# A change to a kernel

A Trainium2 kernel in Tile. Each change is traced through the code before it is run; then its result is given, and at the end why.

## The inputs

From the reference program:

~~~python
D_MODEL = 1024
BATCH = 1
SEQ = 256
DEPTH = 2
BRANCH_WIDTH = 512
N_BRANCHES = 3
SWA_Q_HEADS = 8
SWA_KV_HEADS = 2
SWA_GROUP = SWA_Q_HEADS // SWA_KV_HEADS
SWA_HEAD_DIM = BRANCH_WIDTH // SWA_Q_HEADS
WINDOW = 128
N_BUCKETS = 32
MAX_DISTANCE = 128
CONV_CHANNELS = BRANCH_WIDTH
CONV_WIDTH = 31
MLA_HEADS = 8
MLA_Q_RANK = 256
MLA_KV_RANK = 128
MLA_NOPE_DIM = 64
MLA_ROPE_DIM = 32
MLA_V_DIM = BRANCH_WIDTH // MLA_HEADS
ROPE_THETA = 10000.0
Q_BLOCK = 128
D_FF = 4 * D_MODEL
EPS = 1e-6
NEG_INF = -1e30
IN_SPLIT_SIZES = (
    SWA_Q_HEADS * SWA_HEAD_DIM,
    SWA_KV_HEADS * SWA_HEAD_DIM,
    SWA_KV_HEADS * SWA_HEAD_DIM,
    2 * CONV_CHANNELS,
    MLA_Q_RANK,
    MLA_KV_RANK,
    MLA_ROPE_DIM,
    N_BRANCHES * D_MODEL,
)
IN_COLS = sum(IN_SPLIT_SIZES)
IN_SPLIT_POINTS = tuple(sum(IN_SPLIT_SIZES[: i + 1]) for i in range(len(IN_SPLIT_SIZES) - 1))
GRID_W = 64
CTX_LEN = 256
RET_HEADS = 4
RET_DK = 128
RET_DV = 128
RET_CHUNK = 128
NA_HEADS = 8
def setup_inputs(seed=0):
    out = dict(first_inputs(seed))
    for name, value in second_inputs(seed + 1).items():
        if name != "x":
            out[name + "_2"] = value
    return out
def setup_inputs(seed=0):
    import zlib
    import numpy as np
    out = dict(_drawn_inputs(seed))
    spreads = {}
    factors = {'swa_sinks': 7.705,
     'g_q_norm': 8.0,
     'g_kv_norm': 4.817,
     'b_dw': 2.871,
     'b_conv_ln': 5.753,
     'ctx_2': 3.421,
     'b_mod_2': 5.042,
     'ab_log_decay_2': 28.64,
     'ab_rpb_2': 64.0,
     'pool_scale_2': 5.812,
     'moe_b_r1_2': 40.706,
     'moe_b_r2_2': 46.406}
    for name, (base, spread) in spreads.items():
        noise = np.random.default_rng([zlib.crc32(name.encode()), seed]).standard_normal(out[name].shape)
        drawn = base * np.exp(spread * noise) if base else spread * noise
        out[name] = jnp.asarray(drawn.astype(out[name].dtype))
    for name, factor in factors.items():
        out[name] = (out[name] * factor).astype(out[name].dtype)
    return out
~~~

## The kernel

This version passes the check below. Parts that the changes do not touch are left out, as marked.

~~~python
import math
from contextlib import ExitStack
import numpy as np
import concourse.bass as bass
import concourse.tile as tile
from concourse import mybir
F32 = mybir.dt.float32
F32R = mybir.dt.float32r
BF16 = mybir.dt.bfloat16
U32 = mybir.dt.uint32
I32 = mybir.dt.int32
AF = mybir.ActivationFunctionType
# ... lines 13 to 43 left out
def consts_k():
    return [("ident", np.eye(128)), ("ones", np.ones((128, 128)))]
# ... lines 46 to 144 left out
def host_b(i):
# ... lines 146 to 157 left out
    out["wr"] = np.ascontiguousarray(w.reshape(2, 8, 128, 40).transpose(2, 0, 1, 3)).reshape(128, -1)
# ... lines 159 to 185 left out
def host_a(i):
# ... lines 187 to 212 left out
    out["xT"] = np.ascontiguousarray(np.asarray(i["x"])[0].T.reshape(8, 128, 256).transpose(1, 0, 2))
# ... lines 214 to 232 left out
class K:
# ... lines 234 to 239 left out
    def pool(self, st, name, bufs=1, **kw):
        return st.enter_context(self.tc.tile_pool(name=name, bufs=bufs, reuse_waits="tile", **kw))
# ... lines 242 to 246 left out
    def split(self, raw):
        nc = self.nc
        hi = self.whp.tile([128, 2048], F32R, name="wh")
        nc.scalar.copy(hi, raw)
# ... lines 251 to 259 left out
        nc.tensor.matmul(ps, wh, xh, start=start, stop=False, skip_group_check=True)
        nc.tensor.matmul(ps, wh, xl, start=False, stop=False, skip_group_check=True)
        nc.tensor.matmul(ps, wl, xh, start=False, stop=stop, skip_group_check=True)
    def mmt(self):
        return self.pmm.tile([128, 2, 256], F32, name="mm")
    def smt(self):
        return self.psm.tile([128, 512], F32, name="sm")
# ... lines 267 to 277 left out
    def gproj(self, srcs, x, blocks=4, width=512, kh=4, banks=None, k0=0, last=True):
        nc = self.nc
        banks = banks or [self.mmt() for _ in range(blocks // 2)]
        for s, src in enumerate(srcs):
# ... lines 282 to 285 left out
            for lows in ((0, 1),) if final else ((0,), (1,)):
                for b in range(blocks):
                    for k in range(kh):
                        kk = s * kh + k
                        cs = slice(b * 128, b * 128 + 128)
                        ps = banks[b // 2][:, b % 2, :]
# ... lines 292 to 299 left out
        return banks
    def grows(self, srcs, x):
        nc = self.nc
        banks = [self.mmt().rearrange("p a b -> p (a b)") for _ in range(2)]
        for s, src in enumerate(srcs):
# ... lines 305 to 307 left out
            for b in range(2):
                tk = slice(b * 128, b * 128 + 128)
                for a, w in ((0, wh), (1, wh), (0, wl)):
                    for k in range(4):
                        kk = s * 4 + k
                        nc.tensor.matmul(banks[b], x(a, kk)[:, tk], w[:, k, :], start=(kk == 0 and a == 0 and w is wh),
                                         stop=(kk == 7 and w is wl), skip_group_check=True)
            yield
        return banks
# ... lines 317 to 319 left out
    def split_to(self, src, scale=None, hi=None, lo=None):
        nc = self.nc
        if scale is None:
            nc.scalar.copy(hi, src)
# ... lines 324 to 327 left out
    def rsqrt(self, y, v, w, iters=3):
        nc = self.nc
        a = self.sp.tile([128, w], F32, name=f"rsq{w}")
        nc.vector.tensor_single_scalar(a.bitcast(I32), v.bitcast(I32), 1, op=ALU.logical_shift_right)
        nc.vector.tensor_scalar(y.bitcast(I32), a.bitcast(I32), -1, 0x5F3759DF, op0=ALU.mult, op1=ALU.add)
        for _ in range(iters):
# ... lines 334 to 337 left out
    def s256(self, name, bufs=1):
        return self.sp.tile([128, 256], F32, name=name, bufs=bufs)
    def setup(self):
        nc, t = self.nc, self.t
        self.pmm = self.pool(self.ctx, "pmm", 3, space=PSUM)
        self.pmod = self.pool(self.ctx, "pmod", 1, space=PSUM)
        self.psm = self.pool(self.ctx, "psm", 3, space=PSUM)
        self.pmd = self.pool(self.ctx, "pmd", 1, space=PSUM)
        self.xT = self.cp.tile([128, 8, 256], F32, name="xT")
        for h in range(2):
            nc.sync.dma_start(self.xT[:, 4 * h:4 * h + 4, :], t["xT"][:, 4 * h:4 * h + 4, :])
        ck = self.const(self.cp, consts_k(), "ck", "cK")
        self.ident, self.ones = ck("ident"), ck("ones")
    def open_ab(self):
        st = self.sab = ExitStack()
        self.wp = self.pool(st, "wp", 4)
        self.whp = self.pool(st, "whp", 2)
        self.wlp = self.pool(st, "wlp", 2)
        self.hp = self.pool(st, "hp", 1)
        self.sp = self.pool(st, "sp", 1)
        self.ptp = self.pool(st, "ptp", 3)
    def open_a(self):
        nc, t = self.nc, self.t
        self.sy = ExitStack()
        self.py = self.pool(self.sy, "py", 4, side="right")
        st = self.sa = ExitStack()
        self.pa = self.pool(st, "pa", 1, side="right")
# ... lines 365 to 370 left out
    def a4(self, name, tag, bufs, shape=(128, 4, 256), dt=F32):
# ... lines 372 to 375 left out
        return self.py.tile([128, 4, 256], F32R, name=name, tag="y")
# ... lines 377 to 403 left out
    def t5_bias(self):
        nc, t = self.nc, self.t
        st = ExitStack()
        tp = self.pool(st, "t5", 1, side="right")
# ... lines 408 to 448 left out
        for j in range(6):
            oh = tp.tile([128, 4, 512], BF16, name="oh", bufs=2)
            nc.vector.tensor_scalar(oh, rep[:, :, j * 512:(j + 1) * 512], rel[:, 8:9], None, op0=ALU.is_equal)
            ps = self.smt()
# ... lines 453 to 457 left out
            nc.scalar.copy(ev, ps)
            nc.gpsimd.dma_start(d2[:, :, j * 512:(j + 1) * 512], ev)
        st.close()
# ... lines 461 to 469 left out
    def rms_in(self, gname, l):
# ... lines 471 to 473 left out
        for k in range(8):
            gc = g[:, l * 8 + k:l * 8 + k + 1]
            hi, lo = x(0, k), x(1, k)
            nc.scalar.mul(hi, self.xT[:, k, :], gc)
            nc.vector.scalar_tensor_tensor(lo, self.xT[:, k, :], gc, hi.bitcast(F32), op0=ALU.mult, op1=ALU.subtract)
# ... lines 479 to 487 left out
    def rms_stat(self, r, squares):
        nc = self.nc
        ps = self.smt()
# ... lines 491 to 495 left out
    def square_sum(self, out, part, squares):
        nc = self.nc
        for h in range(4):
            sq = squares((128, 2, 256))
            nc.scalar.activation(sq, self.xT[:, 2 * h:2 * h + 2, :], AF.Square)
# ... lines 501 to 505 left out
        nc.scalar.copy(strips, part)
# ... lines 507 to 509 left out
    def layer_a(self, l):
# ... lines 511 to 517 left out
        first = self.split_ins
# ... lines 519 to 521 left out
        if l == 0:
            self.open_a()
            t5 = self.t5_bias()
            with self.tc.issue_after(first):
                next(t5)
        C, P = self.C, self.P
        rb = self.b2(rinv)
        ua, ug = self.ring("ua"), self.ring("ug")
        for banks, dst in zip(bu, (ua, ug)):
            for b, ps in enumerate(banks):
                mul(dst[:, 2 * b:2 * b + 2, :], ps, rb)
# ... lines 533 to 536 left out
        banks = self.proj([win[l, 2, h] for h in range(2)], xg)
        kT, vT = self.a4("kT", "kT", 1, (128, 256)), self.mp((128, 256))
        mul(kT, banks[0][:, 0, :], rinv)
        mul(vT, banks[0][:, 1, :], rinv)
        ps = self.smt()
        vr = self.sp.tile([128, 2, 128], F32, name="vr")
        for b in range(2):
            nc.tensor.transpose(ps[:, b * 128:(b + 1) * 128], vT[:, b * 128:(b + 1) * 128], self.ident)
        nc.vector.tensor_copy(vr.rearrange("p a b -> p (a b)"), ps[:, 0:256])
        cc = self.ring("cc", (128, 3, 256))
        mul(cc[:, 2, :], banks[1][:, 0, :], rinv)
# ... lines 548 to 550 left out
        mul(kt[64:128, 0, :], banks[1][0:64, 1, :], kr[0:64, :])
        mul(kt[64:128, 1, :], banks[1][64:128, 1, :], kr[64:128, :])
        nc.vector.tensor_add(kf[0][64:128, 0, :], kt[64:128, 0, :], kt[64:128, 1, :])
        ps = self.proj([t["wcq"][l]], xg, blocks=2, width=256, kh=8)[0]
        mul(cc[:, 0:2, :], ps, rb)
# ... lines 556 to 559 left out
        banks = self.proj([win[l, 3, h] for h in range(2)], xg)
        qT = self.a4("qT", "qT", 1)
        for b, ps in enumerate(banks):
            mul(qT[:, 2 * b:2 * b + 2, :], ps, rb)
        if l == 0:
# ... lines 565 to 567 left out
            nc.gpsimd.dma_start(self.wr.rearrange("p l k c -> p (l k c)"), t["wr"])
# ... lines 569 to 573 left out
        def gate(i):
            banks = yield from self.gproj([win[l, 4 + i, h] for h in range(2)], xg)
            g = self.a4("gate", *(("z", 2) if i < 2 else ("gate", 3)))
            for b, ps in enumerate(banks):
                mul(g[:, 2 * b:2 * b + 2, :], ps, rb)
# ... lines 579 to 585 left out
        def branch(n):
            y = ys[n]
            for c in range(2):
                banks = self.proj([t["wbr"][l, 2 * n + c]], lambda part, k: y[part][:, k, :])
                g = gates[2 * n + c]
                for b, ps in enumerate(banks):
# ... lines 592 to 608 left out
        for _ in branch(2):
            pass
        self.through(gate(3))
        for _ in branch(1):
            pass
        for _ in mods:
# ... lines 615 to 619 left out
        for c in range(2):
            banks = self.proj([t["wout"][l, c, h] for h in range(2)], zx)
            for b, ps in enumerate(banks):
                sl = slice(4 * c + 2 * b, 4 * c + 2 * b + 2)
                nc.vector.tensor_add(self.xT[:, sl, :], self.xT[:, sl, :], ps)
        self.dump(f"xm{l}", self.xT)
# ... lines 626 to 631 left out
        self.dump(f"xl{l}", self.xT)
# ... lines 633 to 635 left out
        live = set(range(len(gens)))
# ... lines 637 to 644 left out
    def attend(self, qk, nkeys, scale, bias, sink, pv):
        nc = self.nc
        per = 512 // nkeys
        sm8 = lambda n: self.sp.tile([128, 8], F32, name=n, bufs=2)
        mx, nm, den, rd, es = sm8("mx"), sm8("nm"), sm8("den"), sm8("rd"), sm8("es")
        for g in range(2):
# ... lines 651 to 653 left out
            for hh in range(0, 4, per):
                ps = self.smt()
# ... lines 656 to 665 left out
            nc.vector.tensor_scalar(nm[:, hs], mx[:, hs], -1.0, None, op0=ALU.mult)
            yield
            for i in range(4):
                nc.scalar.activation(pt[:, i, :], pt[:, i, :], AF.Exp, bias=nm[:, h0 + i:h0 + i + 1],
# ... lines 670 to 675 left out
            for kt in range(nkeys // 128):
                ps = self.smt()
                for i in range(4):
                    nc.tensor.transpose(ps[:, i * 128:(i + 1) * 128], pt[:, i, kt * 128:(kt + 1) * 128], self.ident)
                sb = self.ptp.tile([128, 4, 128], F32, name="PT")
                nc.scalar.copy(sb.rearrange("p a b -> p (a b)"), ps)
# ... lines 682 to 685 left out
    def swa(self, l, qT, kT, vr):
        nc, P = self.nc, self.P
        yh, yl = self.ytile("yah"), self.ytile("yal")
        sink = P("sink")[:, l * 8:l * 8 + 8]
        for blk in range(2):
            nk = 128 * (blk + 1)
            k0 = 0 if blk == 0 else 128
            yps = self.pmd.tile([128, 512], F32, name="md")
# ... lines 694 to 696 left out
            def pv(g, sbs):
                for kt, sb in enumerate(sbs):
# ... lines 699 to 706 left out
    def mla_norm(self, l, cc):
# ... lines 708 to 710 left out
        ps = self.smt()
# ... lines 712 to 724 left out
    def mla_prep(self, l, cc):
# ... lines 726 to 732 left out
        for hp in range(4):
            pk = self.smt()
            nc.tensor.matmul(pk[:, 0:256], wkv[:, hp * 128:(hp + 1) * 128], cc[:, 2, :], start=True, stop=True)
            for i in range(2):
                h = hp * 2 + i
                nc.scalar.copy(kf[h // 4][0:64, h % 4, :], pk[i * 64:(i + 1) * 64, 0:256])
# ... lines 739 to 742 left out
        for b in range(2):
            pv = self.smt()
            nc.tensor.matmul(pv, cc[:, 2, b * 128:(b + 1) * 128], wkv[:, 512:1024], start=True, stop=True)
            nc.scalar.copy(vr[:, b, :], pv)
        qf = self.qf = [self.a4("qf0", "qf", 2), self.a4("qf1", "qf", 2)]
        for hp in range(4):
            pq = self.smt()
# ... lines 750 to 755 left out
    def mla(self, l):
        nc, C = self.nc, self.C
        qf, kf, vr = self.qf, self.kf, self.vr
        yh, yl = self.ytile("ych"), self.ytile("ycl")
        for blk in range(2):
            nk = 128 * (blk + 1)
            cm = C("cm1")[:, 128:256] if blk == 0 else C("cm1")
            yps = self.pmd.tile([128, 4, 128], F32, name="md")
            def qk(h):
                return qf[h // 4][:, h % 4, blk * 128:(blk + 1) * 128], kf[h // 4][:, h % 4, 0:nk]
            def pv(g, sbs):
                for i in range(4):
                    h = 4 * g + i
                    for kt, sb in enumerate(sbs):
# ... lines 770 to 791 left out
    def conv_tail(self, l, acc):
        nc, P = self.nc, self.P
        ps = self.smt()
        for c in range(4):
            nc.tensor.matmul(ps[:, 0:256], self.ones, acc[:, c, :], start=(c == 0), stop=(c == 3))
        mu = self.s256("mr")
        nc.vector.tensor_scalar(mu, ps[:, 0:256], 1.0 / 512, None, op0=ALU.mult)
        nc.vector.tensor_sub(acc, acc, self.b2(mu, 4))
        sq = self.ring("csq")
        nc.scalar.activation(sq, acc, AF.Square)
        ps = self.smt()
# ... lines 803 to 814 left out
        yh, yl = self.ytile("ybh"), self.ytile("ybl")
        self.split_to(acc, 0.5, hi=yh, lo=yl)
        return yh, yl
    def mlp(self, l, side):
# ... lines 819 to 821 left out
        acc = [self.smt() for _ in range(3)] + [self.pmd.tile([128, 512], F32, name="md")]
        def up(g):
            banks = self.proj([t["wup"][l, g, h] for h in range(2)], xg)
            hh, hl = self.ytile("hh"), self.ytile("hl")
            for b, ps in enumerate(banks):
# ... lines 827 to 830 left out
                nc.scalar.copy(hh[:, sl, :], r)
# ... lines 832 to 852 left out
        for g in range(1, 8):
# ... lines 854 to 856 left out
            if g == 1:
                ps = self.pmod.tile([128, 2, 256], F32, name="mod")
# ... lines 859 to 864 left out
        for b in range(4):
# ... lines 866 to 868 left out
            nc.vector.tensor_add(self.xT[:, sl, :], self.xT[:, sl, :], tmp)
    def mod_setup(self):
        nc = self.nc
        cv = self.PB("cvec")
        sg = self.sp.tile([128, 16], F32, name="csg")
        nc.scalar.activation(sg, cv, AF.Tanh, scale=0.5)
        nc.vector.scalar_tensor_tensor(sg, sg, 1.0, cv, op0=ALU.add, op1=ALU.mult)
        sc = self.cp.tile([128, 8, 32], F32, name="sc32")
# ... lines 877 to 880 left out
    def mods(self, i):
        nc = self.nc
        w = self.t["wmod"][i].rearrange("(p k) c -> p k c", k=8)
        for g in range(3):
            ps = self.pmod.tile([128, 512], F32, name="mod")
# ... lines 886 to 891 left out
            rows = self.mp((128, 512))
            nc.scalar.copy(rows, ps)
            pt = self.pmod.tile([128, 512], F32, name="mod")
            for j in range(4):
                nc.tensor.matmul(pt[:, j * 8:(j + 1) * 8], rows[:, j * 128:(j + 1) * 128], self.PB("modsel"), start=True,
# ... lines 897 to 907 left out
    def open_b(self):
        st = self.sbx = ExitStack()
        self.pb = self.pool(st, "pb", 1, side="right")
        self.pbn = self.pool(st, "pbn", 1, side="right")
# ... lines 912 to 920 left out
    def decay_tables(self):
        nc = self.nc
        lg = self.lg = self.pb.tile([128, 8], F32, name="lg")
        s8 = lambda n: self.sp.tile([128, 8], F32, name=n)
# ... lines 925 to 963 left out
    def modulated(self, src, sh, sc, hi, lo):
        nc = self.nc
        for k in range(8):
            tmp = self.mp((128, 256))
            nc.vector.tensor_scalar(tmp, src(k), sc[:, k:k + 1], sh[:, k:k + 1], op0=ALU.mult, op1=ALU.add)
            nc.scalar.copy(hi(k), tmp)
# ... lines 970 to 976 left out
    def ctx_part(self):
        nc, t, x = self.nc, self.t, self.cxm
        src = lambda c: [t["wab"][c, h] for h in range(2)]
        kc, vc, kd = (self.n4(n, (128, 2, 512)) for n in ("kc", "vc", "kd"))
        for b, ps in enumerate(self.rows_proj(src(0), x)):
            nc.vector.tensor_copy(kc[:, b, :], ps)
        for b, ps in enumerate(self.rows_proj(src(1), x)):
            nc.vector.tensor_copy(vc[:, b, :], ps)
        wd = self.sp.tile([128, 2, 2, 4], F32, name="cdec")
        lgv = self.lg.rearrange("p (d h) -> p d h", d=2)
        for d in range(2):
            for b in range(2):
                nc.vector.tensor_scalar(wd[:, d, b, :], lgv[:, d, :], self.CB("cpos")[:, 2 * d + b:2 * d + b + 1], None,
                                        op0=ALU.mult)
        nc.scalar.activation(wd, wd, AF.Exp)
        self.St = self.pb.tile([128, 2, 4, 128], F32, name="St")
        for d in range(2):
            nc.vector.tensor_mul(kd.rearrange("p b (h e) -> p (b h) e", h=4), kc.rearrange("p b (h e) -> p (b h) e", h=4),
                                 wd[:, d].rearrange("p b h -> p (b h)")[:, :, None].to_broadcast([128, 8, 128]))
            ps = self.smt()
            for h in range(4):
                for b in range(2):
                    nc.tensor.matmul(ps[:, h * 128:(h + 1) * 128], kd[:, b, h * 128:(h + 1) * 128],
                                     vc[:, b, h * 128:(h + 1) * 128], start=(b == 0), stop=(b == 1),
                                     skip_group_check=True)
            nc.scalar.copy(self.St[:, d].rearrange("p h e -> p (h e)"), ps)
        self.nkc = self.pbn.tile([128, 4, 256], F32, name="nkc")
        for b, ps in enumerate(self.proj(src(2), x)):
            nc.vector.tensor_copy(self.nkc[:, 2 * b:2 * b + 2, :], ps)
        self.nvc = self.pbn.tile([128, 2, 512], F32, name="nvc")
        for b, ps in enumerate(self.rows_proj(src(3), x)):
            nc.vector.tensor_copy(self.nvc[:, b, :], ps)
    def rope_x(self, banks, dst, tab):
        nc = self.nc
        c, s = self.CB(tab + "c"), self.CB(tab + "s")
        for b, ps in enumerate(banks):
            o = dst[:, 2 * b:2 * b + 2, :]
            tmp = self.mp()
            nc.vector.tensor_mul(o, ps, self.b2(c))
            nc.vector.tensor_mul(tmp[0:64], ps[64:128], self.b2(s)[64:128])
            nc.vector.tensor_mul(tmp[64:128], ps[0:64], self.b2(s)[0:64])
            nc.vector.tensor_add(o, o, tmp)
    def mixer(self):
        nc, t = self.nc, self.t
        m = self.mc[0]
        x = self.xhalves()
        self.modulated(lambda k: self.xT[:, k, :], m[:, 0:8], m[:, 8:16], lambda k: x(0, k), lambda k: x(1, k))
        nc.vector.tensor_scalar(self.xT, self.xT, ALPHA, None, op0=ALU.mult)
        src = lambda c: [t["wab"][c, h] for h in range(2)]
        nqT = self.n4("nqT")
        for b, ps in enumerate(self.proj(src(6), x)):
            nc.vector.tensor_copy(nqT[:, 2 * b:2 * b + 2, :], ps)
        nkT = self.n4("nkT")
        for b, ps in enumerate(self.proj(src(2), x)):
            nc.vector.tensor_copy(nkT[:, 2 * b:2 * b + 2, :], ps)
        nv = self.n4("nv", (128, 2, 512))
        for b, ps in enumerate(self.rows_proj(src(3), x)):
            nc.vector.tensor_copy(nv[:, b, :], ps)
        out, args = {}, []
        def g_na():
            out["na"] = yield from self.na(nqT, nkT, nv)
        def g_ret():
            rq, rk = self.n4("rq"), self.n4("rk")
            rv, rg = self.n4("rv", (128, 2, 512)), self.n4("rg", (128, 2, 512))
            self.rope_x((yield from self.gproj(src(4), x)), rq, "q")
            self.rope_x((yield from self.gproj(src(0), x)), rk, "k")
            for b, ps in enumerate((yield from self.grows(src(1), x))):
                nc.vector.tensor_copy(rv[:, b, :], ps)
            for b, ps in enumerate((yield from self.grows(src(5), x))):
                tg = self.mp((128, 512))
                nc.scalar.activation(tg, ps, AF.Tanh, scale=0.5)
                nc.vector.scalar_tensor_tensor(rg[:, b, :], tg, 1.0, ps, op0=ALU.add, op1=ALU.mult)
            args.extend((rq, rk, rv, rg))
        def g_prep():
            yield
            for l in range(2):
                self.route_prep(l)
                yield
        self.weave([(g_na(), 16), (g_ret(), NAW), (g_prep(), 3), (iter(()), 1)])
        out["ret"] = self.through(self.retention(*args))
        for c in range(2):
            banks = None
            for s, key in ((1, "na"), (0, "ret")):
# ... lines 1060 to 1069 stand in the diff
        self.aff, self.mod1, self.mod2, self.rc = {}, {}, {}, {}
        for i, j, m, o in ((0, 0, 0, 24), (0, 1, 1, 0), (1, 0, 1, 24)):
            c = (i * 2 + j) * 8
            gs, bs = g[:, c:c + 8], b[:, c:c + 8]
            sh, sc = self.mc[m][:, o:o + 8], self.mc[m][:, o + 8:o + 16]
            t = self.cp.tile([128, 2, 8], F32, name=f"aff{i}{j}")
            nc.vector.tensor_scalar(t[:, 0, :], gs, ALPHA, None, op0=ALU.mult)
            nc.vector.tensor_scalar(t[:, 1, :], bs, ALPHA, None, op0=ALU.mult)
            self.aff[i, j] = t
            t = (self.cp if j else self.sp).tile([128, 2, 8], F32, name=f"mod{i}{j}")
            nc.vector.tensor_mul(t[:, 0, :], gs, sc)
            nc.vector.tensor_mul(t[:, 1, :], bs, sc)
            nc.vector.tensor_add(t[:, 1, :], t[:, 1, :], sh)
            self.mod1[i, j] = t
    def route_prep(self, l):
        nc = self.nc
        ab, W = self.mod1[l, 0], self.wr[:, l]
        ps = self.smt()
        for k in range(8):
            nc.tensor.matmul(ps[:, 40:80], ab[:, 1, k:k + 1].to_broadcast([128, 128]), W[:, k, :], start=(k == 0), stop=(k == 7))
        rc = self.rc[l] = self.cp.tile([128, 2, 40], F32, name=f"rc{l}")
        nc.vector.tensor_add(rc[:, 1], ps[:, 40:80], self.PB("br")[:, l * 40:(l + 1) * 40])
        nc.vector.tensor_mul(W, W, ab[:, 0, :, None].to_broadcast([128, 8, 40]))
        ps = self.smt()
        for k in range(8):
            nc.tensor.matmul(ps[:, 0:40], self.ones, W[:, k, :], start=(k == 0), stop=(k == 7))
        nc.vector.tensor_copy(rc[:, 0], ps[:, 0:40])
        ps = self.smt()
        nc.tensor.transpose(ps[0:16, 0:128], ab.rearrange("p a k -> p (a k)"), self.ident)
        r = self.mp((128, 128))[0:16]
        nc.vector.tensor_copy(r, ps[0:16, 0:128])
        d = self.t["scr_mod"][l]
# ... lines 1102 to 1123 stand in the diff
        V.tensor_scalar(v, mv[:, :, 1], 1e-5, None, op0=ALU.add)
        self.rsqrt(r, v, 2)
        V.scalar_tensor_tensor(nm, mv[:, :, 0], -1.0, r, op0=ALU.mult, op1=ALU.mult)
        return banks, mv[:, :, 0], r, nm
    def spread(self, ps, cols):
        for b in range(2):
            self.nc.tensor.matmul(ps[:, b * 128:(b + 1) * 128], cols[:, b:b + 1].to_broadcast([128, 128]), self.ident,
                                  start=True, stop=True)
        return self.b2(ps)
    def state(self, i, j, mu, r, ps, order=(0, 1, 2, 3)):
        nc, ha, a = self.nc, self.xT, self.aff[i, j]
        mu, r = self.spread(ps[:, 0, :], mu), self.spread(ps[:, 1, :], r)
        for h in order:
            sl = slice(2 * h, 2 * h + 2)
            nc.vector.tensor_sub(ha[:, sl, :], ha[:, sl, :], mu)
            nc.vector.tensor_mul(ha[:, sl, :], ha[:, sl, :], r)
            for k in (2 * h, 2 * h + 1):
                nc.scalar.activation(ha[:, k, :], ha[:, k, :], AF.Identity, bias=a[:, 1, k:k + 1], scale=a[:, 0, k:k + 1])
# ... lines 1142 to 1148 stand in the diff
                cs = slice(c * 512, (c + 1) * 512)
                V.scalar_tensor_tensor(o[:, c], banks[b][c], mu[:, b:b + 1], self.gb[:, 0, cs], op0=ALU.subtract, op1=ALU.mult)
                V.scalar_tensor_tensor(o[:, c], o[:, c], r[:, b:b + 1], self.gb[:, 1, cs], op0=ALU.mult, op1=ALU.add)
                nc.sync.dma_start(out[b * 128:(b + 1) * 128, cs], o[:, c])
    def na(self, nqT, nkT, nv):
        nc = self.nc
        yh, yl = self.ytile("nah"), self.ytile("nal")
        s8 = lambda n: self.sp.tile([128, 8], F32, name=n, bufs=2)
        stat = [[s8(n) for n in ("den", "mx", "nm", "rd")] for _ in range(2)]
        Ps, yps = {}, {}
        def front(u):
            blk, h = u // 8, u % 8
            den, mx, nm, rd = stat[blk]
            pr = slice((h % 2) * 64, (h % 2) * 64 + 64)
            hc = slice(h, h + 1)
            q = nqT[pr, h // 2, blk * 128:(blk + 1) * 128]
            ps = self.smt()
            nc.tensor.matmul(ps[:, 0:256], q, nkT[pr, h // 2, :], start=True, stop=True)
            nc.tensor.matmul(ps[:, 256:512], q, self.nkc[pr, h // 2, :], start=True, stop=True)
            P = Ps[u] = self.ptp.tile([128, 512], F32, name="nP", tag="PT")
            nc.vector.scalar_tensor_tensor(P[:, 0:256], ps[:, 0:256], 0.125, self.nb[:, blk, h, :], op0=ALU.mult, op1=ALU.add)
            nc.vector.tensor_scalar(P[:, 256:512], ps[:, 256:512], 0.125, None, op0=ALU.mult)
            nc.vector.tensor_reduce(mx[:, hc], P, axis=AX.X, op=ALU.max)
            nc.vector.tensor_scalar(nm[:, hc], mx[:, hc], -1.0, None, op0=ALU.mult)
            nc.scalar.activation(P, P, AF.Exp, bias=nm[:, hc], accum_out=den[:, hc])
            nc.vector.reciprocal(rd[:, hc], den[:, hc])
            nc.vector.tensor_scalar(P, P, rd[:, hc], None, op0=ALU.mult)
        def back(u):
            blk, h = u // 8, u % 8
            pr = slice((h % 2) * 64, (h % 2) * 64 + 64)
            if h == 0:
                yps[blk] = self.pmd.tile([128, 4, 128], F32, name="md")
            P = Ps.pop(u)
            pt = self.smt()
            for kt in range(4):
                nc.tensor.transpose(pt[:, kt * 128:(kt + 1) * 128], P[:, kt * 128:(kt + 1) * 128], self.ident)
            sb = self.pbn.tile([128, 4, 128], F32, name="nPT", bufs=2)
            nc.scalar.copy(sb.rearrange("p a b -> p (a b)"), pt)
            for kt in range(4):
                v = nv[:, kt, h * 64:(h + 1) * 64] if kt < 2 else self.nvc[:, kt - 2, h * 64:(h + 1) * 64]
                nc.tensor.matmul(yps[blk][pr, h // 2, :], v, sb[:, kt, :], start=(kt == 0), stop=(kt == 3),
                                 skip_group_check=True)
            if h == 7:
                sl = slice(blk * 128, (blk + 1) * 128)
                self.split_to(yps[blk], hi=yh[:, :, sl], lo=yl[:, :, sl])
        front(0)
        front(1)
        for u in range(16):
            yield
            if u < 14:
                front(u + 2)
            back(u)
        return yh, yl
    def retention(self, rq, rk, rv, rg):
        nc, CB = self.nc, self.CB
        o = self.n4("oret", (128, 2, 512))
        w = self.s256("mr")
        st = w[:, 0:48].rearrange("p (b h k) -> p b h k", b=2, h=4)
        mv = w[:, 48:64].rearrange("p (b h k) -> p b h k", b=2, h=4)
        va, r = w[:, 64:72], w[:, 72:80]
        ops = [self.pmod.tile([128, 512], F32, name="mod"), self.pmd.tile([128, 512], F32, name="md")]
        parts = {}
        def front(h):
            att, qd = self.mp(), self.pb.tile([128, 2, 256], F32, name="qd", bufs=2)
            ps = self.smt().rearrange("p (a b) -> p a b", a=2)
            for j in range(2):
                nc.tensor.matmul(ps[:, j, :], rk[:, h, j * 128:(j + 1) * 128], rq[:, h, :], start=True, stop=True)
            nc.vector.tensor_mul(att, ps, self.MT[:, h])
            for d in range(2):
                nc.scalar.activation(qd[:, d, :], CB("qpos")[:, d * 256:(d + 1) * 256], AF.Exp,
                                     scale=self.lg[:, d * 4 + h:d * 4 + h + 1])
            nc.vector.tensor_mul(qd, qd, self.b2(rq[:, h, :]))
            parts[h] = att, qd
        def back(h):
            att, qd = parts.pop(h)
            for b in range(2):
                tk = slice(b * 128, (b + 1) * 128)
                out = ops[b][:, h * 128:(h + 1) * 128]
                for j in range(2):
                    nc.tensor.matmul(out, att[:, j, tk], rv[:, j, h * 128:(h + 1) * 128], start=(j == 0), stop=False,
                                     skip_group_check=True)
                for d in range(2):
                    nc.tensor.matmul(out, qd[:, d, tk], self.St[:, d, h, :], start=False, stop=(d == 1),
                                     skip_group_check=True)
        front(0)
        for h in range(4):
            yield
            if h < 3:
                front(h + 1)
            back(h)
            for b in range(2):
                hs = slice(h * 128, (h + 1) * 128)
                nc.vector.bn_stats(st[:, b, h, :], ops[b][:, hs])
                nc.vector.bn_aggr(mv[:, b, h, :], st[:, b, h, :])
                nc.vector.scalar_tensor_tensor(o[:, b, hs], ops[b][:, hs], mv[:, b, h, 0:1], rg[:, b, hs], op0=ALU.subtract,
                                               op1=ALU.mult)
        nc.vector.tensor_scalar(va.rearrange("p (b h) -> p b h", b=2), mv[:, :, :, 1], 1e-5, None, op0=ALU.add)
        self.rsqrt(r, va, 8)
        yield
        yh, yl = self.ytile("rth"), self.ytile("rtl")
        for b in range(2):
            o4 = o[:, b].rearrange("p (h e) -> p h e", h=4)
            nc.vector.tensor_mul(o4, o4, r[:, 4 * b:4 * b + 4, None].to_broadcast([128, 4, 128]))
            ps = self.smt().rearrange("p (a b) -> p a b", a=4)
            for h in range(4):
                nc.tensor.transpose(ps[:, h, :], o[:, b, h * 128:(h + 1) * 128], self.ident)
            sl = slice(b * 128, (b + 1) * 128)
            self.split_to(ps, 0.5, hi=yh[:, :, sl], lo=yl[:, :, sl])
        return yh, yl
    def pool_prep(self):
        nc, t = self.nc, self.t
        self.plw = self.pc.tile([128, 4, 2, 256], F32, name="plw")
        nc.gpsimd.dma_start(self.plw.rearrange("p g k c -> p (g k c)"), t["poolw"])
        self.band = self.pc.tile([128, 4, 2, 136], F32, name="band")
        nc.gpsimd.dma_start(self.band.rearrange("p g b c -> p (g b c)"), t["cP"])
        for g in range(4):
            for k in range(2):
                kk = 2 * g + k
                nc.gpsimd.tensor_scalar(self.plw[:, g, k, :], self.plw[:, g, k, :], self.mod1[0, 1][:, 0, kk:kk + 1], None,
                                        op0=ALU.mult)
        self.pls2 = self.sp.tile([128, 8], F32, name="pls2")
        nc.vector.tensor_mul(self.pls2, self.PB("psc"), self.mc[1][:, 16:24])
    def pool_mixer(self):
        nc, ha = self.nc, self.xT
        V = nc.vector
        banks, mu, r, nm = self.rows()
        xr = self.trp.tile([128, 2, 1024], F32, name="xr", tag="tr")
        for c in (1, 0):
            cs = slice(c * 512, (c + 1) * 512)
            nc.scalar.activation(xr[:, 0, cs], banks[0][c], AF.Identity, bias=nm[:, 0:1], scale=r[:, 0:1])
            V.tensor_scalar(xr[:, 1, cs], banks[1][c], mu[:, 1:2], r[:, 1:2], op0=ALU.subtract, op1=ALU.mult)
        self.state(0, 1, mu, r, self.pmd.tile([128, 2, 256], F32, name="md"), (3, 2, 1, 0))
        zs = {}
        def window(g):
            ps = self.smt().rearrange("p (a b) -> p a b", a=2)
            for k in range(2):
                kk = 2 * g + k
                for b in range(2):
                    nc.tensor.matmul(ps[:, k, b * 120:b * 120 + 136], xr[:, b, kk * 128:(kk + 1) * 128], self.band[:, g, b, :],
                                     start=(k + b == 0), stop=(b == 1), skip_group_check=True)
            zs[g] = self.hdp.tile([128, 2, 256], F32, name="plz", tag="hT" if g % 2 else "hd")
            nc.scalar.copy(zs[g], ps)
        def mix(g):
            ps = self.smt().rearrange("p (a b) -> p a b", a=2)
            for e in range(2):
                for k in range(2):
                    nc.tensor.matmul(ps[:, e, :], self.plw[:, g, k, e * 128:(e + 1) * 128], zs[g][:, k, :], start=(k == 0),
                                     stop=(k == 1))
            for e in range(2):
                kk = 2 * g + e
                V.scalar_tensor_tensor(ha[:, kk, :], ps[:, e, :], self.pls2[:, kk:kk + 1], ha[:, kk, :], op0=ALU.mult,
                                       op1=ALU.add)
        window(3)
        window(2)
        mix(3)
        window(1)
        mix(2)
# ... lines 1306 to 1312 stand in the diff
        flat = lambda ps: ps.rearrange("p a b -> p (a b)")
# ... lines 1314 to 1326 stand in the diff
            nc.tensor.transpose(psl[:, b * 40:b * 40 + 40], lT[:, b * 128:(b + 1) * 128], self.ident[0:40, 0:40])
        rc, lgt, nr = self.rc[l], sm("lgt", 40), sm("nr", 40)
        for b in range(2):
            V.tensor_scalar(nr[:, b], rc[:, 0], nm[:, b:b + 1], None, op0=ALU.mult)
            V.tensor_add(nr[:, b], nr[:, b], rc[:, 1])
# ... lines 1332 to 1338 stand in the diff
                                     scale=r[:, b:b + 1])
        def top(x, n, name):
            m8, i8, ix = sm(name + "m", 8), sm(name + "i", 8, U32), sm(name + "x", n)
            for b in range(2):
                V.max(m8[:, b], x[:, b])
                V.max_index(i8[:, b], m8[:, b], x[:, b])
            V.tensor_copy(ix, i8[:, :, 0:n])
            return m8, ix
        gm, gi = top(lgt[:, :, 0:8], 1, "g")
        off, le = sm("off", 4), sm("le", 32)
        for b in range(2):
            V.tensor_scalar(off[:, b], iota[:, 0:4], gi[:, b], -1.0e38, op0=ALU.not_equal, op1=ALU.mult)
        for b in range(2):
            V.tensor_tensor(le[:, b].rearrange("p (g e) -> p g e", g=4), lgt[:, b, 8:40].rearrange("p (g e) -> p g e", g=4),
                            off[:, b, :, None].to_broadcast([128, 4, 8]), op=ALU.add)
        em, ei = top(le, 2, "e")
        A, o2 = sm("selA", 32, BF16), sm("o2", 32)
        for b in range(2):
            V.tensor_scalar(o2[:, b], iota[:, 0:32], ei[:, b, 1:2], None, op0=ALU.is_equal)
        for b in range(2):
            V.scalar_tensor_tensor(A[:, b], iota[:, 0:32], ei[:, b, 0:1], o2[:, b], op0=ALU.is_equal, op1=ALU.add)
        ps = self.smt()
        nc.tensor.matmul(ps[:, 0:64], self.trib, A.rearrange("p b e -> p (b e)"), start=True, stop=False, skip_group_check=True)
        nc.tensor.matmul(ps[:, 32:64], self.oneb, A[:, 0], start=False, stop=True, skip_group_check=True)
        pos = sm("pos", 32)
        V.tensor_scalar(pos, A, -1.0, 1000.0, op0=ALU.add, op1=ALU.mult)
        V.tensor_add(pos, pos, ps[:, 0:64].rearrange("p (b e) -> p b e", b=2))
        dms = [None] * 16
        def dispatch(p):
            d = self.dmp.tile([128, 2, 2, 64], F32, name="Dm")
            V.tensor_tensor(d, CC("iota")[:, None, None, 0:64].to_broadcast([128, 2, 2, 64]),
                            pos[:, :, 2 * p:2 * p + 2, None].to_broadcast([128, 2, 2, 64]), op=ALU.is_equal)
            dms[p] = d.rearrange("p b e s -> p b (e s)")
        xsel, sct, wsl = [None] * 16, [None] * 16, [None] * 16
        def gather(p):
            dispatch(p)
            xsel[p] = self.xsp.tile([128, 8, 128], F32, name="xs")
        def gather_half(p, h):
            ps = self.pmod.tile([128, 4, 128], F32, name="mod") if h else self.mmt().rearrange("p a b -> p (a b)").rearrange(
                "p (k s) -> p k s", k=4)
            for k in range(4):
                kk = h * 4 + k
                for b in range(2):
                    nc.tensor.matmul(ps[:, k, :], tr[:, b, kk * 128:(kk + 1) * 128], dms[p][:, b], start=(b == 0),
                                     stop=(b == 1))
            ab = self.mod2[l]
            for k in range(4):
                kk = h * 4 + k
                if k % 2:
                    nc.scalar.activation(xsel[p][:, kk, :], ps[:, k, :], AF.Identity, bias=ab[:, 1, kk:kk + 1],
                                         scale=ab[:, 0, kk:kk + 1])
                else:
                    V.tensor_scalar(xsel[p][:, kk, :], ps[:, k, :], ab[:, 0, kk:kk + 1], ab[:, 1, kk:kk + 1], op0=ALU.mult,
                                    op1=ALU.add)
        def scatter(p):
            d = dms[p]
            ps = self.pmod.tile([128, 2, 256], F32, name="mod")
            for b in range(2):
                nc.tensor.transpose(ps[:, 0, b * 128:(b + 1) * 128], d[:, b], self.ident)
            for b in range(2):
                nc.tensor.matmul(ps[:, 1, 0:2], d[:, b], comb[:, b, 2 * p:2 * p + 2], start=(b == 0), stop=(b == 1),
                                 skip_group_check=True)
            s = self.scp.tile([128, 256], F32R, name="sct")
            w = self.scp.tile([128, 1], F32, name="wsl")
            V.tensor_copy(s, ps[:, 0, :])
            V.tensor_copy(w[0:64], ps[0:64, 1, 0:1])
            V.tensor_copy(w[64:128], ps[64:128, 1, 1:2])
            sct[p], wsl[p] = s, w
        wts = self.wts
        late = []
        def gateup(p):
            x = xsel[p]
            outs = []
            for j in range(2):
                ps = flat(self.mmt())
                for k in range(8):
                    for e in range(2):
                        mm = nc.tensor.matmul(ps[e * 64:(e + 1) * 64, :], x[:, k, e * 64:(e + 1) * 64],
                                         wts[l, p][j][e][k // 4][:, (k % 4) * 512:(k % 4 + 1) * 512], start=(k == 0),
                                         stop=(k == 7), skip_group_check=True)
# ... lines 1419 to 1439 left out
        V.tensor_reduce(gs, ge, axis=AX.X, op=ALU.add)
# ... lines 1441 to 1443 left out
        V.tensor_scalar(w1, w2, 1.0, None, op0=ALU.add)
# ... lines 1445 to 1453 left out
        self.state(l, 0, mu, r, self.pmod.tile([128, 2, 256], F32, name="mod"))
        ps = self.smt()
# ... lines 1456 to 1458 left out
        V.scalar_tensor_tensor(ov, pos, 63.5, comb, op0=ALU.is_ge, op1=ALU.mult)
        cnt = self.sp.tile([128, 1], F32, name="cnt")
        V.tensor_reduce(cnt, ps[:, 0:32], axis=AX.X, op=ALU.max)
        cnti = self.sp.tile([128, 1], I32, name="cnti")
        V.tensor_copy(cnti, cnt)
        cnts = self.cnts = self.sp.tile([128, 32], I32, name="cnts")
        V.tensor_copy(cnts, ps[:, 0:32])
        acc = [self.smt() for _ in range(3)] + [self.pmd.tile([128, 512], F32, name="md")]
        acc = [a.rearrange("p (a b) -> p a b", a=2) for a in acc]
        def down(p, hd):
            ps = flat(self.mmt())
            for k in range(4):
                mm = nc.tensor.transpose(ps[:, k * 128:(k + 1) * 128], hd[:, k * 128:(k + 1) * 128], self.ident)
            hT = self.hdp.tile([128, 4, 128], F32, name="hT")
            nc.scalar.copy(hT.rearrange("p a b -> p (a b)"), ps)
# ... lines 1474 to 1476 left out
            for half in range(2):
                ps = flat(self.mmt())
# ... lines 1479 to 1484 left out
                yh = self.yp.tile([128, 512], F32R, name="yh")
# ... lines 1486 to 1523 left out
        for k in range(8):
            V.scalar_tensor_tensor(self.xT[:, k, :], acc[k // 2][:, k % 2, :], m[:, 40 + k:41 + k], self.xT[:, k, :],
                                   op0=ALU.mult, op1=ALU.add)
    def load(self, n=1):
        t, nc = self.t, self.nc
        for _ in range(n):
# ... lines 1530 to 1540 left out
            for i, (e, h) in enumerate(((0, 0), (1, 0), (0, 1), (1, 1)) if cols else ((0, 0), (0, 1), (1, 0), (1, 1))):
# ... lines 1542 to 1548 left out
    def open_mw(self):
        st = self.smw = ExitStack()
        self.mwp = self.pool(st, "mwp", 1, side="right")
        self.wts, self.nload = {}, 0
        self.mws = [self.mwp.tile([128, 2048], F32, name="mw", tag=f"mw{i}") for i in range(12)]
    def open_c(self):
        st = self.sc = ExitStack()
        pc = self.pc = self.pool(st, "pc")
# ... lines 1557 to 1560 left out
        self.xsp = self.pool(st, "xsp", 2)
        self.trp = self.pool(st, "trp", 1)
        self.dmp = self.pool(st, "dmp", 3)
        self.scp = self.pool(st, "scp", 3)
        self.hdp = self.pool(st, "hdp", 1)
        self.yp = self.pool(st, "yp", 2)
        self.sp = self.pool(st, "sp3", 1)
# ... lines 1568 to 1572 left out
    def overflow(self, l, ov, cnts, tr):
        nc, t, tc = self.nc, self.t, self.tc
        V = nc.vector
        m = self.mc[l]
        flat = lambda ps: ps.rearrange("p a b -> p (a b)")
        ps = flat(self.mmt())
        for b in range(2):
            nc.tensor.transpose(ps[0:32, b * 128:(b + 1) * 128], ov[:, b, :], self.ident)
# ... lines 1581 to 1586 left out
        for k in range(8):
            ps = self.mmt()
            for b in range(2):
                nc.tensor.transpose(ps[:, 0, b * 128:(b + 1) * 128], tr[:, b, k * 128:(k + 1) * 128], self.ident)
            V.tensor_scalar(tT[:, k, :], ps[:, 0, :], ab[:, 0, k:k + 1], ab[:, 1, k:k + 1], op0=ALU.mult, op1=ALU.add)
        with tc.For_i(0, 32, 1) as i:
# ... lines 1593 to 1595 left out
            with tc.If(rv > 64):
                row = self.yp.tile([128, 256], F32, name="ovr", tag="yh")
                nc.sync.dma_start(row, t["scr_ov"][bass.ds(i, 1), :].broadcast_to([128, 256]))
                hid = [self.yp.tile([128, 2, 256], F32, name="ohd", tag="yl") for _ in range(2)]
                for c in range(4):
                    pg = self.mmt()
                    for j, src in enumerate((t["wg"], t["wu"])):
# ... lines 1603 to 1615 left out
                for d in range(4):
                    ps = self.mmt()
# ... lines 1618 to 1624 left out
                    for k in range(2):
                        dd = d * 2 + k
                        V.scalar_tensor_tensor(self.xT[:, dd, :], ps[:, k, :], m[:, 40 + dd:41 + dd], self.xT[:, dd, :],
                                               op0=ALU.mult, op1=ALU.add)
    def params(self):
        nc, t = self.nc, self.t
        self.cp = self.pool(self.ctx, "const")
        po, pw = offsets(PA_W)
        pa = self.cp.tile([128, pw], F32, name="ppa")
        nc.scalar.dma_start(pa, t["pA"])
        bo, bw = offsets(PB_W)
        pb = self.cp.tile([128, bw], F32, name="ppb")
# ... lines 1637 to 1639 left out
        self.mc = [self.cp.tile([128, 48], F32, name="mc0"), self.cp.tile([128, 48], F32, name="mc1")]
        self.mctx = self.cp.tile([128, 16], F32, name="mctx")
        self.wr = self.cp.tile([128, 2, 8, 40], F32, name="wr")
    def run(self, out):
# ... lines 1644 to 1650 left out
        for k in range(8):
            nc.vector.scalar_tensor_tensor(self.xT[:, k, :], self.xT[:, k, :], self.P("gfin")[:, k:k + 1], r,
                                           op0=ALU.mult, op1=ALU.mult)
        self.dump("xf", self.xT)
# ... lines 1655 to 1661 left out
        self.moe(0)
        self.pool_mixer()
        self.moe(1, (1, 0))
# ... lines 1665 to 1687 left out
~~~

## The check

Each version is built for the chip and then run in the instruction-level simulator with its race detector on. The run must end, and the outputs must be finite and agree with the reference within bounds. A version can fail by a data race, a semaphore race, a deadlock, NaN or inf, wrong values, a read of memory that it has not written, or a refusal by the build. The simulator fills memory that was never written with NaN and refuses most reads of bytes that still belong to an earlier tile. Tile gives a tile its slot at its first write; tiles of one tag take their slots in the order in which the code first writes them, while other ready work may be reordered; a deadlock over slots is found when the kernel is built.

## Change 1, to the kernel above

~~~diff
--- before.py
+++ after.py
@@ -1060,10 +1060,15 @@
                 y = out[key]
                 banks = self.proj([t["wabo"][c, s]], lambda part, k: y[part][:, k, :], banks=banks, k0=4 * (1 - s),
                                   last=(s == 0))
+                if (c, s) == (1, 1):
+                    self.rows_half(0, True, [self.smt() for _ in range(2)])
+                    self.router_half(0, 0, True)
             for b in range(4):
                 kk = c * 4 + b
                 nc.vector.scalar_tensor_tensor(self.xT[:, kk, :], banks[b // 2][:, b % 2, :], m[:, 16 + kk:17 + kk],
                                                self.xT[:, kk, :], op0=ALU.mult, op1=ALU.add)
+        self.rows_half(1, False, self.flat_banks(1))
+        self.router_half(0, 1, False)
     def affines(self):
         nc = self.nc
         g, b = self.PB("lng"), self.PB("lnb")
@@ -1102,22 +1107,33 @@
         nc.gpsimd.dma_start(d, r)
         t = self.mod2[l] = self.cp.tile([128, 2, 8], F32, name=f"mod2{l}")
         nc.gpsimd.dma_start(t, d.rearrange("(a u) v -> a (u v)", a=2).rearrange("a (p k) -> p a k", k=8))
-    def rows(self, halves=(0, 1)):
+    def rows_half(self, c, first, banks):
+        nc = self.nc
+        if first:
+            self.rb = [[None, None], [None, None]]
+            self.bnst = self.cp.tile([128, 2, 2, 6], F32, name="bnst")
+        for b, ps in enumerate(banks):
+            for k in range(4):
+                nc.tensor.transpose(ps[:, k * 128:(k + 1) * 128], self.xT[:, c * 4 + k, b * 128:(b + 1) * 128], self.ident)
+            nc.vector.bn_stats(self.bnst[:, b, c, :], ps)
+            self.rb[b][c] = ps
+    def router_half(self, l, c, first):
+        if first:
+            self.psl = self.smt()
+        for k in range(4 * c, 4 * c + 4):
+            self.nc.tensor.matmul(self.psl[0:40, 0:256], self.wr[:, l, k, :], self.xT[:, k, :],
+                                  start=(first and k == 4 * c), stop=(not first and k == 4 * c + 3))
+    def flat_banks(self, n):
+        if n == 0:
+            return [self.mmt().rearrange("p a b -> p (a b)") for _ in range(2)]
+        return [self.mmt().rearrange("p a b -> p (a b)"), self.mmt().rearrange("p a b -> p (a b)")]
+    def rows(self, halves=()):
         nc = self.nc
         V = nc.vector
-        banks = [[None, None], [None, None]]
-        st = self.sp.tile([128, 2, 2, 6], F32, name="bnst")
+        for n, c in enumerate(halves):
+            self.rows_half(c, n == 0, self.flat_banks(n))
+        banks, st = self.rb, self.bnst
         mv = self.sp.tile([128, 2, 2], F32, name="bnmv")
-        for n, c in enumerate(halves):
-            for b in range(2):
-                if n + b < 2:
-                    ps = self.mmt().rearrange("p a b -> p (a b)")
-                else:
-                    ps = self.pmod.tile([128, 512], F32, name="mod")
-                for k in range(4):
-                    nc.tensor.transpose(ps[:, k * 128:(k + 1) * 128], self.xT[:, c * 4 + k, b * 128:(b + 1) * 128], self.ident)
-                V.bn_stats(st[:, b, c, :], ps)
-                banks[b][c] = ps
         for b in range(2):
             V.bn_aggr(mv[:, b, :], st[:, b])
         v, r, nm = (self.sp.tile([128, 2], F32, name=x) for x in ("rowv", "rowr", "rown"))
@@ -1142,7 +1158,7 @@
     def final(self, out):
         nc = self.nc
         V = nc.vector
-        banks, mu, r, _ = self.rows()
+        banks, mu, r, _ = self.rows((0, 1))
         for b in range(2):
             o = self.xsp.tile([128, 2, 512], F32, name="fin", tag="xs")
             for c in range(2):
@@ -1306,7 +1322,7 @@
         window(0)
         mix(1)
         mix(0)
-    def moe(self, l, halves=(0, 1)):
+    def moe(self, l, halves=()):
         nc, t, CC, tc = self.nc, self.t, self.CC, self.tc
         V = nc.vector
         m = self.mc[l]
@@ -1314,13 +1330,10 @@
         sm = lambda name, n, dt=F32: self.sp.tile([128, 2, n], dt, name=name)
         bc = lambda a, n: a.to_broadcast([128, 2, n])
         iota = CC("iota")
-        psl = self.smt()
         for n, c in enumerate(halves):
-            for k in range(4 * c, 4 * c + 4):
-                nc.tensor.matmul(psl[0:40, 0:256], self.wr[:, l, k, :], self.xT[:, k, :], start=(k == 4 * halves[0]),
-                                 stop=(k == 4 * halves[1] + 3))
+            self.router_half(l, c, n == 0)
         lT = self.sp.tile([40, 256], F32, name="lT")
-        nc.scalar.copy(lT, psl[0:40, 0:256])
+        nc.scalar.copy(lT, self.psl[0:40, 0:256])
         banks, mu, r, nm = self.rows(halves)
         psl = self.smt()
         for b in range(2):
@@ -1332,7 +1345,7 @@
         for b in range(2):
             V.scalar_tensor_tensor(lgt[:, b], psl[:, b * 40:b * 40 + 40], r[:, b:b + 1], nr[:, b], op0=ALU.mult, op1=ALU.add)
         tr = self.trp.tile([128, 2, 1024], F32, name="tr")
-        for c in halves:
+        for c in range(2):
             for b in range(2):
                 nc.scalar.activation(tr[:, b].rearrange("p (k a) -> p k a", k=8)[:, :, c * 64:(c + 1) * 64],
                                      banks[b][c].rearrange("p (a k) -> p k a", k=8), AF.Identity, bias=nm[:, b:b + 1],
~~~

### Trace

1. The diff, hunk by hunk.
 - `mixer`: at `(c, s) == (1, 1)` it adds `rows_half(0, True, ...)` on two `sm` tiles and `router_half(0, 0, True)` on a third. After the loop it adds `rows_half(1, False, self.flat_banks(1))` on `mm` tiles and `router_half(0, 1, False)`.
 - `rows` is split: `rows_half` fills `self.rb` and `self.bnst`, the latter moved from `sp` to `cp`. `router_half` owns `self.psl`. `flat_banks(n)` hands out PSUM tiles. The default of `rows` becomes `()`.
 - `final`: passes `(0, 1)` to `rows`.
 - `moe`: the default becomes `()`, and the router loop goes through `router_half`.
 - `moe`, `tr` loop: `for c in range(2)`.

2. The data of the mixer call. At `(1, 1)`, c=0 has finished, so `scalar_tensor_tensor` has written `self.xT[:, 0..3, :]`, exactly the k values that `rows_half(0, ...)` transposes and `router_half(0, 0, True)` multiplies. The c=1 pass writes kk 4..7, and only then do `rows_half(1, ...)` and `router_half(0, 1, False)` read k 4..7. `self.wr[:, 0]` was scaled in `route_prep(0)`, run inside `weave` before this loop. Every byte has a writer before its reader, and the dependencies go through tracked tiles. This closes.

3. Accumulation in `self.psl`. The first matmul is k=0 with `start=(True and 0 == 0)`. k=1..6 have neither flag, and k=7 has `stop`. Could another group's start clear its bits between the halves? The Trainium skill's PSUM page says a `first_mm` clears the whole 2 KiB bank for the quadrants written. The tile is [128, 512] fp32, 2048 bytes, one bank to itself, and the projections between the halves use `mm` banks. For halves (1, 0), k=4 starts and k=3 stops, since `c=0, first=False` gives `k == 3`. This closes.

4. Slots in the mixer. `psm` has 3: two `rb` tiles and `psl`. `pmm` has 3: the c=1 projection holds two. `flat_banks(1)` takes two `mm` tiles. One slot can be free, and the other frees when the final adds have read the projection's banks. Those adds do not depend on `rows_half(1, ...)`. So the mixer itself can advance.

5. `moe(0)`. `halves=()` skips the router loop. `lT` copies `self.psl`, `rows(())` reads `self.rb` and `self.bnst`, then `psl = self.smt()` needs a slot. The old `psl` can go after the copy to `lT`. `tr` reads the four `rb` tiles with `nm` and `r`, which need no new `sm` tile. The order inside this function has no cycle of its own, provided that `rb` has no later reader.

6. Does `rb` have a later reader? `pool_mixer` still says `banks, mu, r, nm = self.rows()`. With the old default that rebuilt all four banks from the current `xT`. Now `halves=()` runs no `rows_half`, so `banks, st = self.rb, self.bnst` returns the tiles written in the mixer. `run` prints `self.moe(0)` then `self.pool_mixer()`, and no unchanged line can call the new `rows_half`. So `xr[:, 0, cs]` reads `banks[0][c]`, the PSUM of the mixer.

7. What does that do to slots? A tile is released after all its accessors. The two `sm` tiles in `rb` therefore stay live until the `xr` instructions of `pool_mixer`, and so do the two `mm` tiles. `moe(0)` then wants `acc = [self.smt() for _ in range(3)] + ...`: three accumulators read together at the end by `V.scalar_tensor_tensor(... acc[k // 2] ...)`. With 2 of 3 slots held, `acc[1]` cannot get its first write. Can the `xr` reads run early? `xr` uses `trp`, one slot, tag "tr", held by the `tr` of `moe(0)`. That `tr` is read by every `gather_half` to p=15, through two `xsp` slots that feed `gateup` and `down`, and `overflow` transposes it too. The release of `tr` thus waits for work that needs `acc`, and `acc` waits for `xr`. This is a cycle over slots.

8. `moe(1, (1, 0))`, checked independently. `rows((1, 0))` loops n=0, c=1 and n=1, c=0.
 - n=0: `flat_banks(0)` gives two `self.mmt()`.
 - n=1: `flat_banks(1)` gives two more `self.mmt()`.
 That is four `mm` tiles, while `self.pmm = self.pool(self.ctx, "pmm", 3, space=PSUM)` has three slots. The removed code took `mmt` only where `n + b < 2`, three tiles, and put the fourth in `pmod`.

9. Can one of the first three be freed before the fourth is written? Each holds transposes that the `tr` activation reads with `bias=nm[:, b:b + 1]` and `scale=r[:, b:b + 1]`. `nm` and `r` come from `mv`, written by `V.bn_aggr(mv[:, b, :], st[:, b])` for both b. For b=1 that needs `bnst[:, 1, 0, :]`, the `bn_stats` of the fourth tile. `rsqrt(r, v, 2)` works over both columns, so even b=0's activations wait. The fourth tile's first transpose waits for a release that waits for `bn_stats` of that same tile. No reordering opens this.

10. `final` calls `rows((0, 1))` and takes the same four `mm` tiles; its outputs need `mu` and `r` in the same way. The same cycle stands there.

11. The remaining places. `bnst` in `cp` is 2·2·6 fp32, 96 bytes per partition; successive tiles share one slot, each freed after its `bn_aggr`. `bn_stats` reads one PSUM input on VectorE, which the PSUM page allows. The `tr` loop's change of order writes the same disjoint columns. If the stale banks could be read at all, `pool_mixer` would also normalise with the statistics of the mixer, hence wrong values, but that lies behind the slot cycle.

12. Weighing. Two slot cycles stand on printed lines: four live `mm` tiles on three slots in `moe(1)` and `final`, and `rb` kept alive across `moe(0)` by the unaltered `self.rows()` in `pool_mixer`. Either is met while the kernel is built, before any value is computed. The wrong values of step 11 come second. The forecast is a deadlock over PSUM slots.

Verdict before the run: it deadlocks (chance of passing: 3 in 100).

### Result

The version deadlocked.

~~~text
DeadlockException: Deadlock detected!
Tile xr_14351 (needed by I-14353, InstTensorScalarPtr from kernel.py::1295) is waiting for a slot of tag 'tr' of pool 'trp' (bufs=1); all of that tag's slots are held by tr_11427.
Tile sm_11604 (needed by I-11673, InstMatmult from kernel.py::1513) is waiting for a slot of tag 'sm' (without tag= or offset=, a tile's tag is its name) of pool 'psm' (bufs=3); all of that tag's slots are held by sm_11225, sm_11226, sm_11603.
Tile md_14356 (needed by I-14357, InstMatmult from kernel.py::1146) is waiting for a slot of tag 'md' (without tag= or offset=, a tile's tag is its name) of pool 'pmd' (bufs=1); all of that tag's slots are held by md_11606.
Tile Dm_12257 (needed by I-12258, InstTensorTensor from kernel.py::1382) is waiting for a slot of tag 'Dm' (without tag= or offset=, a tile's tag is its name) of pool 'dmp' (bufs=3); all of that tag's slots are held by Dm_11766, Dm_11925, Dm_12098.
Tile mm_11815 (needed by I-11816, InstMatmult from kernel.py::1496) is waiting for a slot of tag 'mm' (without tag= or offset=, a tile's tag is its name) of pool 'pmm' (bufs=3); all of that tag's slots are held by mm_11301, mm_11302, mm_11802.
Tile yh_11811 (needed by I-11813, InstActivation from kernel.py::326) is waiting for a slot of tag 'yh' (without tag= or offset=, a tile's tag is its name) of pool 'yp' (bufs=2); all of that tag's slots are held by yh_11652, yh_11665.
If the tiles on a line above must be live at the same time, raise bufs= for their tag or give some of them another tag.
  line 1697, in kernel: with tile.TileContext(nc) as tc:
~~~

## Trying a fix

Step 7 found it: `tr_11427` blocks `xr_14351`, while `sm_11225` and `sm_11226` with accumulator `sm_11603` fill `psm` before `sm_11604`. `pool_mixer` must request both halves. Steps 8 to 10 give the second fault: the fourth bank belongs in `pmod`.

~~~diff
--- before.py
+++ after.py
@@ -1127,5 +1127,5 @@
         if n == 0:
             return [self.mmt().rearrange("p a b -> p (a b)") for _ in range(2)]
-        return [self.mmt().rearrange("p a b -> p (a b)"), self.mmt().rearrange("p a b -> p (a b)")]
+        return [self.mmt().rearrange("p a b -> p (a b)"), self.pmod.tile([128, 512], F32, name="mod")]
     def rows(self, halves=()):
         nc = self.nc
@@ -1288,5 +1288,5 @@
         nc, ha = self.nc, self.xT
         V = nc.vector
-        banks, mu, r, nm = self.rows()
+        banks, mu, r, nm = self.rows((0, 1))
         xr = self.trp.tile([128, 2, 1024], F32, name="xr", tag="tr")
         for c in (1, 0):
~~~

`pool_mixer` rebuilds its banks from the current `xT`, so the `tr` activations of `moe(0)` become the last readers of the mixer's banks. Every later `rows` call holds three `mm` tiles and one `mod` tile, as before the change. The mixer now also takes the single `mod` slot, which `retention` frees after its statistics and products. The remaining risk is a use of `mod` or `sm` in the left-out lines of `run`; a pass is likely. Chance of passing: 85 in 100.

The patched version passed the check.

The run confirms the two lines together, not on a chip and neither alone; the patch cures both slot faults and keeps the early half of the mixer. It gives up one freedom: the single `mod` slot is now held into `moe(0)`. "Steps 8 to 10" is too wide: step 10 is false for `final`. Line 1513 is left out, but the numbers `sm_11603`, `sm_11604` and `md_11606` follow the order in which the printed `acc` line requests its tiles.

## Why change 1 failed

A tile takes its slot at its first write, and the slot stays taken until the tile's last access. Before the change, the default `halves=(0, 1)` gave `pool_mixer` banks of its own, and `n + b < 2` sent the fourth to `pmod`. The second fault follows the same rule: in `moe(1)`, three slots cannot hold four tiles whose last readers all wait for the fourth.

On a chip. The build stops while the instructions are being ordered, so no program exists and nothing reaches a chip.

The trace in hindsight. Steps 6 and 7 decided it: the stale `self.rows()` and the circle through `acc`, `tr` and `xr` fit the held tiles in the message.

Step 10 is false where it says that the outputs of `final` "need `mu` and `r` in the same way". In `final` the first `scalar_tensor_tensor` alone reads `banks[b][c]`, and it takes `mu` without `r`. For b=0 that value comes from the `bn_aggr` of b=0, which needs the first and the third tile, so their slots can free before the fourth is written. Step 12 repeats the slip with "in `moe(1)` and `final`".

Steps 8 and 9 hold for `moe(1)`, though the build did not name that cycle, and no run tried it alone. The patched version has the fourth tile in `pmod`, and the stale values of step 11 are gone, as `pool_mixer` recomputes.

To carry over. When a default argument changes from recomputing tiles to returning stored ones, look at every call that relies on the default, and count the slots those tiles hold until that caller's last read. For a claimed slot cycle, check what each read of the held tile really waits for.
